# A change to a kernel

A Trainium2 kernel in Tile. Each change is traced through the code before it is run; then its result is given, and at the end why.

## The inputs

From the reference program:

~~~python
D_MODEL = 1024
BATCH = 1
SEQ = 512
DEPTH = 4
N_MIXERS = 3
N_MLA_LAYERS = (DEPTH + 2) // 3
N_SWA_LAYERS = (DEPTH + 1) // 3
N_FOX_LAYERS = DEPTH // 3
BLOCK = 128
NEG_INF = -1e30
RMS_EPS = 1e-6
LN_EPS = 1e-5
DEEPNORM_ALPHA = (2 * DEPTH) ** 0.25
DEEPNORM_BETA = (8 * DEPTH) ** -0.25
MLA_HEADS = 16
MLA_NOPE_DIM = 64
MLA_ROPE_DIM = 32
MLA_V_DIM = 64
MLA_Q_RANK = 384
MLA_KV_RANK = 256
ROPE_THETA = 10000.0
MLA_WIDTH = MLA_HEADS * MLA_V_DIM
MLA_IN = MLA_Q_RANK + MLA_KV_RANK + MLA_ROPE_DIM + MLA_WIDTH
SWA_Q_HEADS = 16
SWA_KV_HEADS = 4
SWA_GROUP = SWA_Q_HEADS // SWA_KV_HEADS
SWA_HEAD_DIM = 64
WINDOW = 128
SWA_WIDTH = SWA_Q_HEADS * SWA_HEAD_DIM
SWA_KV_WIDTH = SWA_KV_HEADS * SWA_HEAD_DIM
SWA_IN = 2 * SWA_WIDTH + 2 * SWA_KV_WIDTH
FOX_HEADS = 16
FOX_HEAD_DIM = 64
FOX_WIDTH = FOX_HEADS * FOX_HEAD_DIM
FOX_IN = 4 * FOX_WIDTH + FOX_HEADS
kernel_name = "hybrid_mla_swa_fox_deepnorm"
_drawn_inputs = setup_inputs
def setup_inputs(seed: int = 0) -> dict:
    key = jax.random.key(seed)
    ks = jax.random.split(key, 16)
    def nrm(k, shape, scale):
        return jax.random.normal(k, shape, jnp.float32) * scale
    return {
        "x": nrm(ks[0], (BATCH, SEQ, D_MODEL), 1.0),
        "ln_g": 1.0 + nrm(ks[1], (DEPTH, D_MODEL), 0.02),
        "ln_b": nrm(ks[2], (DEPTH, D_MODEL), 0.02),
        "mla_w_in": nrm(ks[3], (N_MLA_LAYERS, D_MODEL, MLA_IN), D_MODEL ** -0.5),
        "mla_q_norm": 1.0 + nrm(ks[4], (N_MLA_LAYERS, MLA_Q_RANK), 0.02),
        "mla_w_q_up": nrm(ks[5], (N_MLA_LAYERS, MLA_Q_RANK, MLA_HEADS * (MLA_NOPE_DIM + MLA_ROPE_DIM)), MLA_Q_RANK ** -0.5),
        "mla_kv_norm": 1.0 + nrm(ks[6], (N_MLA_LAYERS, MLA_KV_RANK), 0.02),
        "mla_w_kv_up": nrm(ks[7], (N_MLA_LAYERS, MLA_KV_RANK, MLA_HEADS * (MLA_NOPE_DIM + MLA_V_DIM)), MLA_KV_RANK ** -0.5),
        "mla_w_out": nrm(ks[8], (N_MLA_LAYERS, MLA_WIDTH, D_MODEL), DEEPNORM_BETA * MLA_WIDTH ** -0.5),
        "swa_w_in": nrm(ks[9], (N_SWA_LAYERS, D_MODEL, SWA_IN), D_MODEL ** -0.5),
        "swa_sinks": nrm(ks[10], (N_SWA_LAYERS, SWA_Q_HEADS), 0.5),
        "swa_w_out": nrm(ks[11], (N_SWA_LAYERS, SWA_WIDTH, D_MODEL), DEEPNORM_BETA * SWA_WIDTH ** -0.5),
        "fox_w_in": nrm(ks[12], (N_FOX_LAYERS, D_MODEL, FOX_IN), D_MODEL ** -0.5),
        "fox_b_f": jax.random.uniform(ks[13], (N_FOX_LAYERS, FOX_HEADS), jnp.float32, 1.0, 4.0),
        "fox_w_out": nrm(ks[14], (N_FOX_LAYERS, FOX_WIDTH, D_MODEL), DEEPNORM_BETA * FOX_WIDTH ** -0.5),
    }
def setup_inputs(seed=0):
    import zlib
    import numpy as np
    out = dict(_drawn_inputs(seed))
    spreads = {}
    factors = {'mla_q_norm': 8.0, 'mla_kv_norm': 8.0, 'swa_sinks': 8.0, 'fox_b_f': 2.877}
    for name, (base, spread) in spreads.items():
        noise = np.random.default_rng([zlib.crc32(name.encode()), seed]).standard_normal(out[name].shape)
        drawn = base * np.exp(spread * noise) if base else spread * noise
        out[name] = jnp.asarray(drawn.astype(out[name].dtype))
    for name, factor in factors.items():
        out[name] = (out[name] * factor).astype(out[name].dtype)
    return out
~~~

## The kernel

This version passes the check below. Parts that the changes do not touch are left out, as marked.

~~~python
import math
from contextlib import ExitStack
from itertools import chain, islice
import numpy as np
import concourse.bass as bass
import concourse.tile as tile
from concourse import mybir
from concourse._compat import with_exitstack
from concourse.masks import make_identity
F32 = mybir.dt.float32
F32R = mybir.dt.float32r
AF = mybir.ActivationFunctionType
ALU = mybir.AluOpType
PSUM = bass.MemoryType.PSUM
DRAM = bass.MemoryType.DRAM
D = 1024
S = 512
NT = S // 128
DEPTH = 4
H = 16
NP = H // 2
ALPHA = float((2 * DEPTH) ** 0.25)
LN_EPS = 1e-5
RMS_EPS = 1e-6
QR, KR = 384, 256
NEG = 1e30
DVE_LO = "O"
SUB = 1024
FOX_FIRST = (("K", 0), ("Q", 0), ("G", 0), ("K", 1), ("Q", 1), ("G", 1))
FOX_REST = (("Q", 2), ("K", 2), ("V", 1), ("Q", 3), ("K", 3), ("G", 2), ("Q", 4), ("K", 4), ("V", 2), ("G", 3), ("Q", 5), ("K", 5),
            ("G", 4), ("Q", 6), ("K", 6), ("G", 5), ("V", 3), ("Q", 7), ("K", 7), ("G", 6), ("G", 7))
def layer_units(kind):
    u = []
    if kind == 0:
        for t in range(3):
            u += [("T", t, 0, SUB), ("T", t, 1, SUB)]
        def V(qd):
            return [("V", qd, 0, 512)]
# ... lines 39 to 45 left out
    elif kind == 1:
        u += [("V", 0, 0, SUB), ("V", 0, 1, SUB), ("K", 0, 0, SUB), ("K", 1, 0, SUB), ("Q", 0, 0, SUB), ("G", 0, 0, SUB),
              ("Q", 1, 0, SUB)]
        for p in range(NP - 1):
            u.append(("G", p + 1, 0, SUB))
            if p + 2 < NP:
                u.append(("Q", p + 2, 0, SUB))
    else:
        u += [("V", 0, 0, SUB), ("V", 0, 1, SUB), ("F", 0, 0, SUB)]
        for n, a in FOX_FIRST + FOX_REST:
            u += [(n, a, 0, SUB), (n, a, 1, SUB)] if n == "V" else [(n, a, 0, SUB)]
    for t in range(2):
        u += [("O", t, s, SUB) for s in range(4)]
    return u
def all_units():
    out = []
    off = 0
    for layer in range(DEPTH):
        for (n, a, b, c) in layer_units(layer % 3):
            out.append(((layer, n, a, b), off, c))
            off += 128 * c
    return out, off
def pack_weights(inp):
    units, total = all_units()
    flat = np.zeros((total,), np.float32)
    def kblk(w, lo=0, hi=None):
        k = w.shape[0] // 128
        return w.reshape(k, 128, w.shape[1])[lo:hi].transpose(1, 0, 2).reshape(128, -1)
    for (layer, n, a, b), off, c in units:
        kind, j = layer % 3, layer // 3
        if kind == 0:
            w_in, w_out = inp["mla_w_in"][j], inp["mla_w_out"][j]
            if n == "T":
                ro = QR + KR
                kr = w_in[:, ro:ro + 32]
                ks = np.concatenate([kr[:, 16:], kr[:, :16]], 1)
                w = np.concatenate([w_in[:, :ro], kr, kr, ks, ks], 1)[:, a * 256:(a + 1) * 256]
                v = kblk(w, 4 * b, 4 * b + 4)
            elif n == "QK":
                wq = inp["mla_w_q_up"][j]
                wk = inp["mla_w_kv_up"][j].reshape(KR, H, 128)[:, 2 * a:2 * a + 2, :64].reshape(KR, 128)
                parts = []
                for h in (2 * a, 2 * a + 1):
                    wh = wq[:, h * 96:(h + 1) * 96]
                    nope, r1, r2 = wh[:, :64], wh[:, 64:80], wh[:, 80:96]
                    cols = [nope, r1, r2, r2, r1] if h % 2 == 0 else [r1, r2, r2, r1, nope]
                    parts.append(kblk(np.concatenate(cols, 1)))
                v = np.concatenate(parts + [kblk(wk)], 1)
            elif n == "V":
                wv = inp["mla_w_kv_up"][j].reshape(KR, H, 128)[:, 4 * a:4 * a + 4, 64:].reshape(KR, 256)
                v = kblk(wv)
            elif n == "G":
                g0 = QR + KR + 32
                v = kblk(w_in[:, g0 + a * 128:g0 + (a + 1) * 128])
        elif kind == 1:
# ... lines 101 to 103 left out
            elif n in ("K", "Q", "G"):
                g0 = {"Q": 0, "K": 1024, "G": 1536}[n]
                v = kblk(w_in[:, g0 + a * 128:g0 + (a + 1) * 128])
        else:
            w_in, w_out = inp["fox_w_in"][j], inp["fox_w_out"][j]
            if n == "V":
# ... lines 110 to 117 left out
def shape_consts():
    mask = np.zeros((128, S), np.float32)
    r = np.arange(128)
    mask[:, S - 128:] = np.where(r[None, :] <= r[:, None], 0.0, NEG)
    inv = (np.float32(10000.0) ** (-np.arange(0, 32, 2, dtype=np.float32) / np.float32(32))).astype(np.float32)
    ang = np.arange(S, dtype=np.float32)[:, None] * inv[None, :]
    cos, sin = np.cos(ang).astype(np.float32), np.sin(ang).astype(np.float32)
    c0 = -(96.0 ** -0.5)
# ... lines 126 to 131 left out
    slopes = 2.0 ** (-8.0 * np.arange(1, H + 1, dtype=np.float32) / H)
    dist = (r[:, None] + 128 - np.arange(256)[None, :]).astype(np.float32)
    ok = (dist >= 0) & (dist < 128)
    ali = np.where(ok[None], slopes[:, None, None].astype(np.float32) * dist[None], NEG).astype(np.float32)
    return {
        "mask": mask,
# ... lines 138 to 141 left out
class Net:
    def __init__(self, ctx, tc, t):
        self.tc, self.nc, self.t = tc, tc.nc, t
        nc = self.nc
        pool = lambda name, bufs, **k: ctx.enter_context(tc.tile_pool(name=name, bufs=bufs, **k))
# ... lines 147 to 154 left out
        self.p_p = pool("p", 2)
        self.p_g = pool("g", 4)
        self.p_o = pool("o", 2)
        self.p_hc = pool("hc", 1)
        self.p_cq = pool("cq", 1)
        self.p_s = pool("s", 6)
        self.p_st = pool("st", 2)
        self.ps_p = pool("ps_p", 3, space=PSUM)
# ... lines 163 to 165 left out
        self.dram = pool("dr", 1, space=DRAM)
        units, _ = all_units()
        self.units = units
        self.index = {u[0]: i for i, u in enumerate(units)}
        self.split_done = 0
        self.raw_done = 0
        self.raw, self.wh = {}, {}
        self.n = 0
        self.layer = 0
        self.tail_of = 0
        self.pending = []
        self.x_dram = self.dram.tile([NT, 128, D], F32, tag="xd", name="xd")
        self.c_dram = self.dram.tile([H, S], F32, tag="cd", name="cd")
        self.ident = self.const.tile([128, 128], F32, tag="ident", name="ident")
        make_identity(nc, self.ident)
        self.half = self.const.tile([128, 8], F32, tag="half", name="half")
        nc.vector.memset(self.half[:], -0.5)
    def nm(self, s):
        self.n += 1
        return f"{s}_{self.n}"
    def load_consts(self):
        nc, t = self.nc, self.t
        self.mask = self.const.tile([128, S], F32, tag="mask", name="mask")
        nc.sync.dma_start(self.mask[:], t["mask"])
        self.cs = self.const.tile([128, 2, S], F32, tag="cs", name="cs")
        nc.sync.dma_start(self.cs[:], t["cs"])
        self.gain = self.const.tile([128, 2, 5], F32, tag="gain", name="gain")
        nc.sync.dma_start(self.gain[:], t["gain"])
        self.sink = self.const.tile([128, H], F32, tag="sink", name="sink")
        nc.sync.dma_start(self.sink[:], t["sinks"][0:1, :].to_broadcast([128, H]))
        self.nsink = self.const.tile([128, H], F32, tag="nsink", name="nsink")
        nc.vector.tensor_scalar(self.nsink[:], self.sink[:], -1.0, None, op0=ALU.mult)
        self.bf = self.const.tile([H, 1], F32, tag="bf", name="bf")
        nc.sync.dma_start(self.bf[:], t["bf"])
    def _raw(self, i):
        while self.raw_done <= i and self.raw_done < len(self.units):
            k = self.raw_done
            _, off, c = self.units[k]
            r = self.p_wr.tile([128, SUB], F32, tag="wr", name=self.nm("wr"))
            self.nc.sync.dma_start(r[:, :c], self.t["w"][off:off + 128 * c].rearrange("(p n) -> p n", p=128))
            self.raw[k] = r
            self.raw_done += 1
    def _wtile(self, k):
        layer, name, a, b = self.units[k][0]
        if layer and name in "TV" and a == 0:
            pool, tag = ((self.p_qk, "qk"), (self.p_pt, "PT"))[b]
        elif name == "O" and a == 1 and b < 2:
            if b == 0:
                self.cq_w = self.p_cq.tile([128, 4, SUB], F32R, tag="cq", name=self.nm("wo"))
            return [self.cq_w[:, 2 * b + i, :] for i in range(2)]
        else:
            pool, tag = self.p_wh, "wh"
        return [pool.tile([128, SUB], F32R, tag=tag, name=self.nm("w")) for _ in range(2)]
    def _split(self, i):
        nc = self.nc
        while self.split_done <= i and self.split_done < len(self.units):
            k = self.split_done
            u = self.units[k][0]
            if u[0] > self.layer or (u[1] == "O" and u[2] == 1 and u[0] >= self.tail_of):
                return
            c = self.units[k][2]
            self._raw(k)
            w = self._wtile(k)
            r = self.raw.pop(k)
            nc.scalar.copy(w[0][:, :c], r[:, :c])
            eng = nc.vector if self.units[k][0][1] in DVE_LO else nc.gpsimd
            for a in range(0, c, 512):
                b = min(a + 512, c)
                eng.tensor_tensor(w[1][:, a:b], r[:, a:b], w[0][:, a:b].bitcast(F32), op=ALU.subtract)
            self.wh[k] = w
            self.split_done += 1
            self._raw(k + 2)
    def W(self, *key):
        i = self.index[key]
        self._split(i + 3)
        return self.wh[i]
    def mm(self, out, l, r, start, stop):
        self.nc.tensor.matmul(out, l, r, start=start, stop=stop)
    def lo(self, out, src, hi, eng=None):
        (eng or self.nc.vector).tensor_tensor(out, src, hi.bitcast(F32), op=ALU.subtract)
    def bank(self):
        return self.ps_p.tile([128, 512], F32, tag="pp", name=self.nm("pp"))
    def tproj_steps(self, w, off, nk, xh, xl, done, per=4):
        seq = [(0, 0, k) for k in range(nk)] + [(0, 1, k) for k in range(nk)] + [(1, 0, k) for k in range(nk)]
        w = w()
        ps = self.bank()
        for i, (wi, xi, k) in enumerate(seq):
            self.mm(ps[:], w[wi][:, off + k * 128:off + (k + 1) * 128], (xl if xi else xh)(k), i == 0, i == len(seq) - 1)
            if i % per == per - 1 and i + 1 < len(seq):
                yield
        done(ps)
        yield
    def xproj(self, key, done):
        return self.tproj_steps(lambda: self.W(*key), 0, 8, self.xh, self.xl, done)
    def run(self, *gens):
        for g in gens:
            for _ in g:
                pass
    def tokproj_steps(self, out, ws, n, lhs, tb, ks, start, stop, per=8):
        seq = [(k, a, b) for k in ks for (a, b) in ((0, 0), (1, 0), (0, 1))]
        for i, (k, a, b) in enumerate(seq):
            w, off = ws(k)
            self.mm(out, lhs(k, a, tb), w[b][:, off:off + n], start and i == 0, stop and i == len(seq) - 1)
            if i % per == per - 1:
                yield
    def x_transposes(self, xt, tb):
        nc = self.nc
        for g in range(2):
            ps = self.ps_t.tile([128, 512], F32, tag="pt", name=self.nm("pxt"))
# ... lines 275 to 279 left out
            hi = self.xT[:, 0, 4 * g:4 * g + 4, tb * 128:(tb + 1) * 128]
            lo = self.xT[:, 1, 4 * g:4 * g + 4, tb * 128:(tb + 1) * 128]
            nc.scalar.copy(hi, src)
            self.lo(lo, src, hi)
    def xh(self, k):
        return self.xT[:, 0, k, :]
    def xl(self, k):
        return self.xT[:, 1, k, :]
    def xblk(self, k, a, tb):
        return self.xT[:, a, k, tb * 128:(tb + 1) * 128]
    def gate_fin(self, ps):
        nc = self.nc
        g = self.p_g.tile([128, S], F32, tag="g", name=self.nm("g"))
        nc.scalar.activation(g[:], ps[:], AF.Tanh, scale=0.5)
        nc.vector.scalar_tensor_tensor(g[:], in0=g[:], scalar=1.0, in1=ps[:], op0=ALU.add, op1=ALU.mult)
        return g
    def gate(self, key, store, p):
        def done(ps):
            store[p] = self.gate_fin(ps)
        return self.xproj(key, done)
    def v_fin(self, v2, ps, tb):
        nc = self.nc
        src = ps.rearrange("p (h d) -> p h d", d=64)
        nc.scalar.activation(v2[:, tb, :, 0:64], src, AF.Copy, scale=0.5)
        nc.vector.scalar_tensor_tensor(v2[:, tb, :, 64:128], in0=src, scalar=0.5, in1=v2[:, tb, :, 0:64].bitcast(F32),
                                       op0=ALU.mult, op1=ALU.subtract)
    def vproj(self, keys, nk, lhs, store, qd, tbs=range(NT)):
        per = 4 if len(keys) == 2 else nk
        ps = None
        for tb in tbs:
            if tb == NT - 1:
                self.flush()
            ws = [self.W(*k) for k in keys]
            if qd not in store:
                store[qd] = self.p_vo.tile([128, NT, 4, 128], F32R, tag="vo", name=self.nm("v"))
            if tb % 2 == 0:
                ps = self.bank()
            out = ps[:, tb % 2 * 256:tb % 2 * 256 + 256]
            yield from self.tokproj_steps(out, lambda k: (ws[k // per], (k % per) * 256), 256, lhs, tb, range(nk), True, True,
                                            8 if nk == 8 else 6)
            self.v_fin(store[qd], out, tb)
        yield
    def softmax_tail(self, Ps, m, sums, h, sink=None):
        nc = self.nc
        if sink is not None:
            nc.vector.tensor_scalar(m[:], m[:], self.nsink[:, h:h + 1], None, op0=ALU.min)
        for v, c in Ps:
            nc.scalar.activation(v, v, AF.Exp, bias=m[:, c:c + 1], scale=-1.0, accum_out=sums[:, c:c + 1])
        if sink is not None:
            es = self.p_s.tile([128, NT], F32, tag="es", name=self.nm("es"))
            nc.scalar.activation(es[:], m[:], AF.Exp, bias=self.sink[:, h:h + 1], scale=1.0)
            nc.vector.tensor_tensor(sums[:], sums[:], es[:], op=ALU.add)
        rs = self.p_s.tile([128, NT], F32, tag="rs", name=self.nm("rs"))
# ... lines 333 to 338 left out
    def ptile(self, qb):
        return self.p_p.tile([128, 128 * (qb + 1)], F32, tag=f"P{qb}", name=self.nm("P"))
    def attn_s(self, h, st):
        env = {}
        def step(qb):
            if qb == 0:
                env["passes"] = st["passes"](h)
                env["bias"] = st["bias"](h)
                env["m"] = self.p_s.tile([128, NT], F32, tag="m", name=self.nm("m"))
                env["P"] = []
            n = 128 * (qb + 1)
            ps = self.ps_s.tile([128, 512], F32, tag="ss", name=self.nm("ss"))
            for i, (q, k) in enumerate(env["passes"]):
                self.mm(ps[:, :n], q[:, qb * 128:(qb + 1) * 128], k[:, :n], i == 0, i == len(env["passes"]) - 1)
            P = self.ptile(qb)
            env["bias"](qb, ps, P, env["m"])
            env["P"].append((P[:, :n], qb))
            if qb == NT - 1:
                sums = self.p_s.tile([128, NT], F32, tag="sm", name=self.nm("sm"))
# ... lines 358 to 360 left out
    CAUSAL_BANKS = ((0,), (1,), (2, 3))
    def pt_evac(self, ps, n):
        nc = self.nc
        pt = self.p_pt.tile([128, 2, 512], F32R, tag="PT", name=self.nm("PT"))
        nc.scalar.copy(pt[:, 0, :n], ps[:, :n])
        self.lo(pt[:, 1, :n], ps[:, :n], pt[:, 0, :n])
        return pt
    def attn_t(self, h, st):
        nc = self.nc
        def step(kbs):
            Ps = [v for v, _ in st["P"][h]]
            ps = self.ps_t.tile([128, 512], F32, tag="pt", name=self.nm("ptt"))
            c, locs = 0, []
            for kb in kbs:
                locs.append((kb, c))
                for qb in range(kb, NT):
                    nc.tensor.transpose(ps[:, c:c + 128], Ps[qb][:, kb * 128:(kb + 1) * 128], self.ident[:])
                    c += 128
            pt = self.pt_evac(ps, c)
            for kb, c0 in locs:
                st["PT"].setdefault(h, []).append((pt, c0, kb * 128, (NT - kb) * 128, kb))
        return [lambda k=k: step(k) for k in self.CAUSAL_BANKS]
    def attn_pv(self, h, st):
        nc = self.nc
        v2 = st["v2"](h)
        o_ps = self.ps_o.tile([128, 512], F32, tag="oo", name=self.nm("oo"))
        items = st["PT"].pop(h)
        nmm = 2 * len(items)
        i = 0
        for pt, c0, q0, n, kb in items:
            for a in range(2):
                self.mm(o_ps[:, q0:q0 + n], v2(kb), pt[:, a, c0:c0 + n], st["start"](kb) and a == 0, i == nmm - 1)
                i += 1
        p, odd = divmod(h, 2)
        if not odd:
            st["o"] = self.p_o.tile([128, S], F32, tag="o", name=self.nm("o"))
        o = st["o"]
        hc = self.p_hc.tile([128, S], F32, tag="hc", name=self.nm("hc"))
        a, b = (slice(64, 128), slice(0, 64)) if odd else (slice(0, 64), slice(64, 128))
        nc.scalar.copy(hc[a, :], o_ps[b, :])
        nc.vector.tensor_tensor(o[a, :], o_ps[a, :], hc[a, :], op=ALU.add)
        if odd:
            g = st["gate"].pop(p)
            if p % 2 == 0:
                st["oT"].append(self.p_vo.tile([128, 2, 2, S], F32R, tag="vo", name=self.nm("oT")))
            oT = st["oT"][-1]
            nc.gpsimd.tensor_tensor(o[:], o[:], g[:], op=ALU.mult)
            nc.scalar.copy(oT[:, p % 2, 0, :], o[:])
            self.lo(oT[:, p % 2, 1, :], o[:], oT[:, p % 2, 0, :], nc.gpsimd)
    def out_begin(self, layer, st):
        st["acc"] = {}
        st["stat"] = self.p_st.tile([128, NT, 2, 6], F32, tag="stat", name=self.nm("stat"))
        def steps():
            self.load_residual(layer, st)
            for tb in range(3):
                yield from self.out_mm(layer, st, 0, tb, list(range(6)), False)
            for tb in range(3):
                yield from self.out_mm(layer, st, 0, tb, [6], False)
            yield from self.out_mm(layer, st, 0, 3, list(range(7)), False)
            yield from self.out_mm(layer, st, 1, 0, list(range(6)), False)
        st["of"] = steps()
    def out_part(self, layer, st, n):
        if "of" not in st:
            self.out_begin(layer, st)
        yield from islice(st["of"], n)
    def out_mm(self, layer, st, half, tb, ks, stop):
        if (half, tb) not in st["acc"]:
            if (half, tb) in ((0, 3), (1, 0)):
                st["acc"][(half, tb)] = self.ps_s.tile([128, 512], F32, tag="ss", name=self.nm("po"))
            else:
                st["acc"][(half, tb)] = self.bank()
        out = st["acc"][(half, tb)][:]
        oT = st["oT"]
        return self.tokproj_steps(out, lambda k: (self.W(layer, "O", half, k // 2), (k % 2) * 512), 512,
                                  lambda k, a, b: oT[k // 2][:, k % 2, a, b * 128:(b + 1) * 128], tb, ks, ks[0] == 0, stop, 3)
    def out_res(self, layer, st, half, tb, out):
        nc = self.nc
        r = st["r"][tb][:, half * 512:(half + 1) * 512]
        nc.vector.scalar_tensor_tensor(r, in0=r, scalar=ALPHA, in1=out, op0=ALU.mult, op1=ALU.add)
        nc.vector.bn_stats(st["stat"][:, tb, half, :], r)
    def load_residual(self, layer, st):
        nc = self.nc
        st["r"] = []
        for tb in range(NT):
            r = self.p_kk.tile([128, D], F32, tag="kk", name=self.nm("r"))
            src = self.t["x"][tb * 128:(tb + 1) * 128, :] if layer == 0 else self.x_dram[tb]
            nc.sync.dma_start(r[:], src)
            st["r"].append(r)
    def load_gb(self, layer, st):
        nc = self.nc
        gb = []
        for n in ("ln_g", "ln_b"):
            for c in range(0, D, 512):
                r = self.ptile(3) if n == "ln_g" else self.p_o.tile([128, 512], F32, tag="o", name=self.nm(n))
                nc.sync.dma_start(r[:], self.t[n][layer:layer + 1, c:c + 512].to_broadcast([128, 512]))
                gb.append(r)
        st["gb"] = gb
    def layernorm(self, layer, st, tb):
        nc = self.nc
        r = st["r"][tb]
        mv = self.p_s.tile([128, 2], F32, tag="mv", name=self.nm("mv"))
        rstd = self.p_s.tile([128, 1], F32, tag="ve", name=self.nm("ve"))
        with self.tc.high_priority():
            nc.vector.bn_aggr(mv[:], st["stat"][:, tb].rearrange("p a b -> p (a b)"))
            nc.vector.tensor_scalar(rstd[:], mv[:, 1:2], LN_EPS, None, op0=ALU.add)
            nc.gpsimd.tensor_tensor(rstd[:], rstd[:], self.half[:, 0:1], op=ALU.pow)
        halves = [r[:, c * 512:(c + 1) * 512] for c in range(2)]
        for c, v in enumerate(halves):
            nc.vector.scalar_tensor_tensor(v, in0=v, scalar=mv[:, 0:1], in1=st["gb"][c][:], op0=ALU.subtract, op1=ALU.mult)
        for c, v in enumerate(halves):
            nc.vector.scalar_tensor_tensor(v, in0=v, scalar=rstd[:], in1=st["gb"][2 + c][:], op0=ALU.mult, op1=ALU.add)
        dst = self.t["out"][tb * 128:(tb + 1) * 128, :] if layer == DEPTH - 1 else self.x_dram[tb]
        nc.sync.dma_start(dst, r[:])
    def run_heads(self, layer, st, fills):
        st["P"], st["PT"], st["oT"] = {}, {}, []
        for f in st["s_fn"](0, st):
            f()
        for h in range(H - 2):
            sn, tn = st["s_fn"](h + 1, st), st["t_fn"](h, st)
            slots = [sn[:2], sn[2:3], sn[3:]] + [[t] for t in tn] + [[], [lambda: self.attn_pv(h, st)]]
            gens, total = fills[h]
            n, done = len(slots), 0
            gen = chain.from_iterable(gens)
            for i, sl in enumerate(slots):
                for f in sl:
                    f()
                want = (total * (i + 1) + n - 1) // n
                while done < want:
                    next(gen, None)
                    done += 1
            self.run(gen)
        with self.tc.manual_schedule(engines={mybir.EngineType.PE}):
            self.tail(layer, st)
    def tail(self, layer, st):
        h = H - 2
        self.tail_of = layer + 1
        sn, tn, tl = st["s_fn"](h + 1, st), st["t_fn"](h, st), st["t_fn"](h + 1, st)
        f = lambda n: [lambda: self.run(self.out_part(layer, st, n))]
        seq = sn[:2] + tn[:1] + sn[2:3] + tn[1:2] + sn[3:] + tn[2:] + f(4) + [lambda: self.attn_pv(h, st)] + f(6)
        seq += tl[:1] + f(1) + tl[1:] + f(3) + [lambda: self.attn_pv(h + 1, st)] + f(99)
        for s in seq:
            s()
        self.finish(layer, st)
    def finish(self, layer, st):
# ... lines 505 to 507 left out
        self.layer = layer + 1
        for tb in range(NT):
            self.run(self.out_mm(layer, st, 0, tb, [7], True))
            self.out_res(layer, st, 0, tb, st["acc"][(0, tb)][:])
        if not last:
            self.new_xT()
        for tb in range(NT):
            self.run(self.out_mm(layer, st, 1, tb, list(range(8)) if tb else [6, 7], True))
            self.out_res(layer, st, 1, tb, st["acc"][(1, tb)][:])
            self.layernorm(layer, st, tb)
            if tb and not last:
                self.x_transposes(st["r"][tb - 1], tb - 1)
        if not last:
            self.pending.append(lambda: self.x_transposes(st["r"][NT - 1], NT - 1))
    def flush(self):
        while self.pending:
            self.pending.pop(0)()
    def new_xT(self):
        self.xT = self.p_xT.tile([128, 2, 8, S], F32R, tag="xT", name=self.nm("xT"))
    def mla(self, layer):
        nc = self.nc
        j = layer // 3
        st = {"gate": {}, "outs": None}
        krt = self.p_g.tile([128, NT, 2, 64], F32, tag="g", name=self.nm("krt"))
        nc.sync.dma_start(krt[:], self.t["krt"])
        cqk = [self.p_kk.tile([128, 1024], F32, tag="kk", name=self.nm("cqk")) for _ in range(NT)]
        ssq = self.p_s.tile([128, 4, NT], F32, tag="ssq", name=self.nm("ssq"))
        pieces = {0: [(0, 256, 0)], 1: [(0, 128, 1), (128, 128, 2)], 2: [(0, 128, 3)]}
        for t in range(3):
            ws = [self.W(layer, "T", t, 0), self.W(layer, "T", t, 1)]
            for tp in range(2):
                ps = self.bank()
                for i in range(2):
                    tb = 2 * tp + i
                    if tb == NT - 1:
                        self.flush()
                    out = ps[:, i * 256:(i + 1) * 256]
                    self.run(self.tokproj_steps(out, lambda k: (ws[k // 4], (k % 4) * 256), 256, self.xblk, tb, range(8), True, True))
                    nc.vector.tensor_copy(cqk[tb][:, t * 256:(t + 1) * 256], out)
                    for o, n, c in pieces[t]:
                        jk = self.p_hc.tile([128, S], F32, tag="hc", name=self.nm("jk"))
                        nc.scalar.activation(jk[:, :n], out[:, o:o + n], AF.Square, accum_out=ssq[:, c, tb:tb + 1])
        rr = self.p_s.tile([128, NT, 2], F32, tag="rr", name=self.nm("rr"))
        for tb in range(NT):
            for a, n in ((0, QR), (1, KR)):
                v = rr[:, tb, a:a + 1]
                nc.vector.tensor_tensor(v, ssq[:, 2 * a, tb:tb + 1], ssq[:, 2 * a + 1, tb:tb + 1], op=ALU.add)
                nc.vector.tensor_scalar(v, v, 1.0 / n, RMS_EPS, op0=ALU.mult, op1=ALU.add)
            with self.tc.high_priority():
                nc.gpsimd.tensor_tensor(rr[:, tb, :], rr[:, tb, :], self.half[:, :2], op=ALU.pow)
            x = cqk[tb]
            nc.vector.tensor_scalar(x[:, :QR], x[:, :QR], rr[:, tb, 0:1], None, op0=ALU.mult)
            nc.vector.tensor_scalar(x[:, QR:QR + KR], x[:, QR:QR + KR], rr[:, tb, 1:2], None, op0=ALU.mult)
            a, b = x[:, 640:704], x[:, 704:768]
            nc.vector.tensor_tensor(a, a, krt[:, tb, 0, :], op=ALU.mult)
            nc.vector.tensor_tensor(b, b, krt[:, tb, 1, :], op=ALU.mult)
            nc.vector.tensor_tensor(a, a, b, op=ALU.add)
        for p in range(2):
            self.run(self.gate((layer, "G", p, 0), st["gate"], p))
        cT = self.p_cq.tile([128, 2, 5, S], F32R, tag="cq", name=self.nm("cT"))
        for c in range(5):
            ps = self.ps_t.tile([128, 512], F32, tag="pt", name=self.nm("pc"))
            for tb in range(NT):
                nc.tensor.transpose(ps[:, tb * 128:(tb + 1) * 128], cqk[tb][:, c * 128:(c + 1) * 128], self.ident[:])
            g = self.gain[:, j, c:c + 1]
            nc.scalar.activation(cT[:, 0, c, :], ps[:], AF.Copy, scale=g)
            nc.vector.scalar_tensor_tensor(cT[:, 1, c, :], in0=ps[:], scalar=g, in1=cT[:, 0, c, :].bitcast(F32),
                                           op0=ALU.mult, op1=ALU.subtract)
        ps = self.ps_t.tile([128, 512], F32, tag="pt", name=self.nm("pkr"))
        for tb in range(NT):
            nc.tensor.transpose(ps[:64, tb * 128:(tb + 1) * 128], cqk[tb][:, 640:704], self.ident[:])
        kt = [[self.p_kk.tile([128, 2, S], F32R, tag="kk", name=self.nm("kt")) for _ in range(2)] for _ in range(2)]
        for odd in range(2):
            rows = slice(0, 64) if odd else slice(64, 128)
            for b in range(2):
                nc.scalar.copy(kt[odd][b][rows, 0, :], ps[:64, :])
                nc.vector.tensor_copy(kt[odd][b][rows, 1, :], ps[:64, :])
        krh = self.p_g.tile([128, S], F32, tag="g", name=self.nm("krh"))
        nc.vector.tensor_tensor(krh[:64, :], ps[:64, :], kt[1][0][0:64, 0, :].bitcast(F32), op=ALU.subtract)
        for odd in range(2):
            rows = slice(0, 64) if odd else slice(64, 128)
            for b in range(2):
                nc.vector.tensor_copy(kt[odd][b][rows, 1, :], krh[:64, :])
        cqh, cql = (lambda k: cT[:, 0, k, :]), (lambda k: cT[:, 1, k, :])
        ckh, ckl = (lambda k: cT[:, 0, 3 + k, :]), (lambda k: cT[:, 1, 3 + k, :])
        qt = {}
        def kproj(p):
            def done(ps):
                for odd in range(2):
                    rows = slice(64, 128) if odd else slice(0, 64)
                    t = kt[odd][p % 2]
                    nc.scalar.copy(t[rows, 0, :], ps[rows, :])
                    self.lo(t[rows, 1, :], ps[rows, :], t[rows, 0, :])
            return self.tproj_steps(lambda: self.W(layer, "QK", p, 0), 768, 2, ckh, ckl, done, 3)
        def qproj(h):
            p, odd = divmod(h, 2)
            def done(ps):
                nc.vector.tensor_tensor(ps[:], ps[:], self.cs[:, odd, :], op=ALU.mult)
                t = self.p_qk.tile([128, 2, S], F32R, tag="qk", name=self.nm("q"))
                nc.scalar.copy(t[:, 0, :], ps[:])
                self.lo(t[:, 1, :], ps[:], t[:, 0, :])
                qt[h] = t
            return self.tproj_steps(lambda: self.W(layer, "QK", p, 0), 384 * odd, 3, cqh, cql, done, 3)
        def passes(h):
            p, odd = divmod(h, 2)
            q, k = qt.pop(h), kt[odd][p % 2]
            return [(q[:, 0, :], k[:, 0, :]), (q[:, 0, :], k[:, 1, :]), (q[:, 1, :], k[:, 0, :])]
        def bias(h):
            def f(qb, ps, P, m):
                n = 128 * (qb + 1)
                nc.vector.tensor_tensor_reduce(out=P[:, :n], in0=ps[:, :n], in1=self.mask[:, S - n:], scale=1.0, scalar=3e38,
                                               op0=ALU.add, op1=ALU.min, accum_out=m[:, qb:qb + 1])
            return f
        vs = {}
        vlhs = lambda k, a, tb: cT[:, a, 3 + k, tb * 128:(tb + 1) * 128]
        vp = lambda qd, tbs=range(NT): self.vproj([(layer, "V", qd, 0)], 2, vlhs, vs, qd, tbs)
        gp = lambda p: self.gate((layer, "G", p, 0), st["gate"], p)
        st.update(passes=passes, bias=bias, start=lambda kb: kb == 0, s_fn=self.attn_s, t_fn=self.attn_t,
                  v2=lambda h: (lambda kb: vs[h // 4][:, kb, h % 4, :]))
        self.run(kproj(0), qproj(0), qproj(1), vp(0))
        fills = []
        op = lambda n: self.out_part(layer, st, n)
        for p in range(NP - 1):
            g = gp(p + 2) if p + 2 < NP else iter(())
            fills.append(([kproj(p + 1), qproj(2 * p + 2), islice(g, 3)], 8))
            fills.append(([qproj(2 * p + 3)] + ([vp((p + 1) // 2)] if p % 2 else []) + [g], 11 if p % 2 else 6))
        fills[12] = (fills[12][0] + [op(4)], 9)
        fills[13] = (fills[13][0] + [op(6)], 9)
        self.run_heads(layer, st, fills)
    def swa(self, layer):
        nc = self.nc
        st = {"gate": {}, "outs": None}
        ali = self.p_cq.tile([128, H, 256], F32, tag="cq", name=self.nm("ali"))
        nc.sync.dma_start(ali[:], self.t["alibi"])
        vs = {}
        self.run(self.vproj([(layer, "V", 0, 0), (layer, "V", 0, 1)], 8, self.xblk, vs, 0))
        kt = {}
        self.run(self.kproj((layer, "K", 0, 0), kt, 0), self.kproj((layer, "K", 1, 0), kt, 1))
        qt = {}
        qp = lambda p: self.qproj((layer, "Q", p, 0), qt, p)
        gp = lambda p: self.gate((layer, "G", p, 0), st["gate"], p)
        def s_fn(h, st):
            env = {}
            kv = h // 4
            def step(qb):
                if qb == 0:
                    env["m"] = self.p_s.tile([128, NT], F32, tag="m", name=self.nm("m"))
                    env["passes"] = self.stacked_passes(qt, *kt[kv // 2], h, kv % 2)
                    if h % 2 == 1:
                        qt.pop(h // 2)
                    env["P"] = []
                if qb % 2 == 0:
                    env["ps"] = self.ps_s.tile([128, 2, 256], F32, tag="ss", name=self.nm("ss"))
                ps, m, pss = env["ps"], env["m"], env["passes"]
                P = self.ptile(qb)
                k0, n = (0, 128) if qb == 0 else ((qb - 1) * 128, 256)
                for a, (q, k) in enumerate(pss):
                    self.mm(ps[:, qb % 2, 256 - n:], q[:, qb * 128:(qb + 1) * 128], k[:, k0:k0 + n], a == 0, a == len(pss) - 1)
                nc.vector.tensor_tensor_reduce(out=P[:, :n], in0=ps[:, qb % 2, 256 - n:], in1=ali[:, h, 256 - n:],
                                               scale=1.0, scalar=3e38, op0=ALU.add, op1=ALU.min,
                                               accum_out=m[:, qb:qb + 1])
                env["P"].append((P[:, :n], qb))
                if qb == NT - 1:
                    sums = self.p_s.tile([128, NT], F32, tag="sm", name=self.nm("sm"))
                    self.softmax_tail(env["P"], m, sums, h, sink=True)
                    st["P"][h] = env["P"]
            return [lambda qb=qb: step(qb) for qb in range(NT)]
        def t_fn(h, st):
            def step(kbs):
                Ps = [v for v, _ in st["P"][h]]
                blk = lambda qb, own: Ps[qb][:, -128:] if own else Ps[qb][:, :128]
                ps = self.ps_t.tile([128, 512], F32, tag="pt", name=self.nm("ptt"))
                c, locs = 0, []
# ... lines 681 to 687 left out
                for kb, c0 in locs:
                    st["PT"].setdefault(h, []).append((pt, c0, kb * 128, min(256, (NT - kb) * 128), kb))
                if len(st["PT"][h]) == NT:
                    a = st["PT"][h]
                    st["PT"][h] = [a[0], a[2], a[1], a[3]]
            return [lambda k=k: step(k) for k in ((0, 1), (2, 3))]
        st.update(start=lambda kb: kb == 0, s_fn=s_fn, t_fn=t_fn, v2=lambda h: (lambda kb: vs[0][:, kb, h // 4, :]))
        self.run(qp(0), gp(0), qp(1))
        fills = []
        for p in range(NP - 1):
            fills.append(([gp(p + 1)], 6))
            fills.append(([qp(p + 2)] if p + 2 < NP else [self.out_part(layer, st, 6)], 6))
        self.run_heads(layer, st, fills)
    def k_fin(self, ps):
        nc = self.nc
        kl = self.p_kk.tile([128, 2, S], F32R, tag="kk", name=self.nm("kl"))
        kd = self.p_kk.tile([128, 2, S], F32R, tag="kk", name=self.nm("kd"))
        nc.scalar.copy(kl[:, 0, :], ps[:])
        self.lo(kl[:, 1, :], ps[:], kl[:, 0, :])
        for odd in range(2):
            rows = slice(64 * odd, 64 * odd + 64)
            for half in range(2):
                nc.sync.dma_start(kd[64 * half:64 * half + 64, odd, :].bitcast(F32), kl[rows, 0, :].bitcast(F32))
        return kd, kl
    def kproj(self, key, store, p):
        def done(ps):
            store[p] = self.k_fin(ps)
        return self.xproj(key, done)
    def qproj(self, key, store, p):
        nc = self.nc
        def done(ps):
            t = self.p_qk.tile([128, 2, S], F32R, tag="qk", name=self.nm("q"))
            for odd in range(2):
                own = slice(64 * odd, 64 * odd + 64)
                oth = slice(64 - 64 * odd, 128 - 64 * odd)
                nc.scalar.activation(t[own, odd, :], ps[own, :], AF.Copy, scale=-0.125)
                nc.vector.scalar_tensor_tensor(t[oth, odd, :], in0=ps[own, :], scalar=-0.125, in1=t[own, odd, :].bitcast(F32),
                                               op0=ALU.mult, op1=ALU.subtract)
            store[p] = t
        return self.xproj(key, done)
    def stacked_passes(self, qt, kd, kl, h, kside):
        odd = h % 2
        q = qt[h // 2][:, odd, :]
        rows = slice(64 * odd, 64 * odd + 64)
        if odd == kside:
            return [(q, kd[:, kside, :]), (q[rows], kl[rows, 1, :])]
        return [(q, kd[:, kside, :]), (q[rows], kl[rows, 1, :])]
    def fox(self, layer):
        nc = self.nc
        st = {"gate": {}, "outs": None}
        vs, qt, kt = {}, {}, {}
        vp = lambda qd, tbs=range(NT): self.vproj([(layer, "V", qd, 0), (layer, "V", qd, 1)], 8, self.xblk, vs, qd, tbs)
        env = {}
        self.run(vp(0), self.xproj((layer, "F", 0, 0), lambda ps: env.update(ps=ps)))
        ps = env["ps"]
        z = self.p_g.tile([H, S], F32, tag="g", name=self.nm("z"))
        e = self.p_g.tile([H, S], F32, tag="g", name=self.nm("e"))
# ... lines 745 to 750 left out
        cum = self.p_g.tile([H, S], F32, tag="g", name=self.nm("cum"))
# ... lines 752 to 754 left out
        cb = self.p_cq.tile([128, 2, 2, S], F32, tag="cq", name=self.nm("cb"))
        def load_c(h):
            b = h % 2
            nc.sync.dma_start(cb[:, b, 0, :], self.c_dram[h:h + 1, :].to_broadcast([128, S]))
            v = lambda i: cb[:, b, i, :].rearrange("p (a n) -> p a n", n=128)
            nc.gpsimd.tensor_tensor(v(1), v(0), self.mask[:, S - 128:].unsqueeze(1).to_broadcast([128, NT, 128]), op=ALU.add)
        def bias(h):
            load_c(h)
            b = h % 2
            def f(qb, ps, P, m):
                n = 128 * qb
                if qb:
                    nc.vector.tensor_tensor_reduce(out=P[:, :n], in0=ps[:, :n], in1=cb[:, b, 0, :n], scale=1.0, scalar=3e38,
                                                   op0=ALU.add, op1=ALU.min, accum_out=m[:, qb:qb + 1])
                nc.vector.tensor_tensor_reduce(out=P[:, n:n + 128], in0=ps[:, n:n + 128], in1=cb[:, b, 1, n:n + 128], scale=1.0,
                                               scalar=(m[:, qb:qb + 1] if qb else 3e38), op0=ALU.add, op1=ALU.min,
                                               accum_out=m[:, qb:qb + 1])
            return f
        def passes(h):
            p, odd = divmod(h, 2)
            r = self.stacked_passes(qt, kt[p][0], kt[p][1], h, odd)
            if odd:
                qt.pop(p), kt.pop(p)
            return r
# ... lines 779 to 781 left out
        st.update(passes=passes, bias=bias, start=lambda kb: kb == 0, s_fn=self.attn_s, t_fn=self.attn_t,
                  v2=lambda h: (lambda kb: vs[h // 4][:, kb, h % 4, :]))
# ... lines 784 to 786 left out
        fills = [([islice(rest, 12)], 12) for _ in range(H - 4)]
# ... lines 788 to 790 left out
def trunk(ctx, tc, t):
# ... lines 792 to 794 left out
    for tb in range(NT):
        r = net.p_kk.tile([128, D], F32, tag="kk", name=net.nm("x0"))
# ... lines 797 to 801 left out
    for tb in range(NT):
        net.x_transposes(x0[tb], tb)
    for layer in range(DEPTH):
        (net.mla, net.swa, net.fox)[layer % 3](layer)
def kernel(**inputs):
# ... lines 807 to 809 left out
    nm = inp["mla_q_norm"].shape[0]
# ... lines 811 to 824 left out
    for k, v in arrays.items():
        t[k] = nc.dram_tensor(f"in_{k}", v.shape, mybir.dt.from_np(v.dtype), kind="ExternalInput").ap()
        feed[f"in_{k}"] = v
    t["out"] = nc.dram_tensor("out", (S, D), F32, kind="ExternalOutput").ap()
# ... lines 829 to 833 left out
~~~

## The check

Each version is built for the chip and then run in the instruction-level simulator with its race detector on. The run must end, and the outputs must be finite and agree with the reference within bounds. A version can fail by a data race, a semaphore race, a deadlock, NaN or inf, wrong values, a read of memory that it has not written, or a refusal by the build. The simulator fills memory that was never written with NaN and refuses most reads of bytes that still belong to an earlier tile. Tile gives a tile its slot at its first write; tiles of one tag take their slots in the order in which the code first writes them, while other ready work may be reordered; a deadlock over slots is found when the kernel is built.

## Change 1, to the kernel above

~~~diff
--- before.py
+++ after.py
@@ -26,6 +26,7 @@
 NEG = 1e30
 DVE_LO = "O"
 SUB = 1024
+T_ORDER = (((0, 0), (0, 1)), ((1, 0), (1, 1)), ((0, 2), (1, 2)), ((2, 0), (2, 1)), ((0, 3), (1, 3)), ((2, 2), (2, 3)))
 FOX_FIRST = (("K", 0), ("Q", 0), ("G", 0), ("K", 1), ("Q", 1), ("G", 1))
 FOX_REST = (("Q", 2), ("K", 2), ("V", 1), ("Q", 3), ("K", 3), ("G", 2), ("Q", 4), ("K", 4), ("V", 2), ("G", 3), ("Q", 5), ("K", 5),
             ("G", 4), ("Q", 6), ("K", 6), ("G", 5), ("V", 3), ("Q", 7), ("K", 7), ("G", 6), ("G", 7))
@@ -173,6 +174,7 @@
         self.n = 0
         self.layer = 0
         self.tail_of = 0
+        self.hold = len(units)
         self.pending = []
         self.x_dram = self.dram.tile([NT, 128, D], F32, tag="xd", name="xd")
         self.c_dram = self.dram.tile([H, S], F32, tag="cd", name="cd")
@@ -237,7 +239,7 @@
             self._raw(k + 2)
     def W(self, *key):
         i = self.index[key]
-        self._split(i + 3)
+        self._split(max(i, min(i + 3, self.hold)))
         return self.wh[i]
     def mm(self, out, l, r, start, stop):
         self.nc.tensor.matmul(out, l, r, start=start, stop=stop)
@@ -533,35 +535,40 @@
         cqk = [self.p_kk.tile([128, 1024], F32, tag="kk", name=self.nm("cqk")) for _ in range(NT)]
         ssq = self.p_s.tile([128, 4, NT], F32, tag="ssq", name=self.nm("ssq"))
         pieces = {0: [(0, 256, 0)], 1: [(0, 128, 1), (128, 128, 2)], 2: [(0, 128, 3)]}
-        for t in range(3):
+        rr = self.p_s.tile([128, NT, 2], F32, tag="rr", name=self.nm("rr"))
+        def t_block(t, tb, out):
             ws = [self.W(layer, "T", t, 0), self.W(layer, "T", t, 1)]
-            for tp in range(2):
-                ps = self.bank()
-                for i in range(2):
-                    tb = 2 * tp + i
-                    if tb == NT - 1:
-                        self.flush()
-                    out = ps[:, i * 256:(i + 1) * 256]
-                    self.run(self.tokproj_steps(out, lambda k: (ws[k // 4], (k % 4) * 256), 256, self.xblk, tb, range(8), True, True))
-                    nc.vector.tensor_copy(cqk[tb][:, t * 256:(t + 1) * 256], out)
-                    for o, n, c in pieces[t]:
-                        jk = self.p_hc.tile([128, S], F32, tag="hc", name=self.nm("jk"))
-                        nc.scalar.activation(jk[:, :n], out[:, o:o + n], AF.Square, accum_out=ssq[:, c, tb:tb + 1])
-        rr = self.p_s.tile([128, NT, 2], F32, tag="rr", name=self.nm("rr"))
-        for tb in range(NT):
+            self.run(self.tokproj_steps(out, lambda k: (ws[k // 4], (k % 4) * 256), 256, self.xblk, tb, range(8), True, True))
+            nc.vector.tensor_copy(cqk[tb][:, t * 256:(t + 1) * 256], out)
+            for o, n, c in pieces[t]:
+                jk = self.ptile(1 + tb % 2)
+                nc.scalar.activation(jk[:, :n], out[:, o:o + n], AF.Square, accum_out=ssq[:, c, tb:tb + 1])
+        def t_norm(tb):
+            x = cqk[tb]
             for a, n in ((0, QR), (1, KR)):
                 v = rr[:, tb, a:a + 1]
                 nc.vector.tensor_tensor(v, ssq[:, 2 * a, tb:tb + 1], ssq[:, 2 * a + 1, tb:tb + 1], op=ALU.add)
                 nc.vector.tensor_scalar(v, v, 1.0 / n, RMS_EPS, op0=ALU.mult, op1=ALU.add)
             with self.tc.high_priority():
                 nc.gpsimd.tensor_tensor(rr[:, tb, :], rr[:, tb, :], self.half[:, :2], op=ALU.pow)
-            x = cqk[tb]
+            nc.vector.tensor_scalar(x[:, QR:QR + KR], x[:, QR:QR + KR], rr[:, tb, 1:2], None, op0=ALU.mult)
             nc.vector.tensor_scalar(x[:, :QR], x[:, :QR], rr[:, tb, 0:1], None, op0=ALU.mult)
-            nc.vector.tensor_scalar(x[:, QR:QR + KR], x[:, QR:QR + KR], rr[:, tb, 1:2], None, op0=ALU.mult)
             a, b = x[:, 640:704], x[:, 704:768]
             nc.vector.tensor_tensor(a, a, krt[:, tb, 0, :], op=ALU.mult)
             nc.vector.tensor_tensor(b, b, krt[:, tb, 1, :], op=ALU.mult)
             nc.vector.tensor_tensor(a, a, b, op=ALU.add)
+        self.hold = self.index[(layer, "T", 2, 1)]
+        for pair in T_ORDER:
+            ps = self.bank()
+            if pair[0] == (2, 2):
+                self.hold = len(self.units)
+            if pair[0] == (0, NT - 1):
+                self.flush()
+            for i, (t, tb) in enumerate(pair):
+                t_block(t, tb, ps[:, i * 256:(i + 1) * 256])
+            for t, tb in pair:
+                if t == 2:
+                    t_norm(tb)
         for p in range(2):
             self.run(self.gate((layer, "G", p, 0), st["gate"], p))
         cT = self.p_cq.tile([128, 2, 5, S], F32R, tag="cq", name=self.nm("cT"))
~~~

### Trace

1. Hunks in order.
 - `T_ORDER`: six pairs of (t, tb).
 - `self.hold = len(units)`: Python state only.
 - `W`: the lookahead is now `max(i, min(i + 3, self.hold))`. It touches tags "wh", "qk", "PT", "cq" and "wr".
 - `mla`: the loop over t, then tb becomes `t_block` called by `T_ORDER`. PSUM tag "pp", one bank per pair. The junk tile moves from "hc" to `self.ptile(1 + tb % 2)` (tags P1, P2).
 - `t_norm(tb)`: the normalisation, called per block after its t = 2 part, with the two scalings swapped. `hold` is set, then reset at (2, 2); `flush` runs before (0, 3).

2. Junk tile. `ptile(1)` has 256 fp32 columns and `ptile(2)` has 384. The widest piece is `(0, 256, 0)`, so `jk[:, :n]` with n = 256 just fits P1. ScalarE reads PSUM and writes SBUF, which is legal. No one reads `jk`. Closed.

3. Are the `ssq` columns written before `t_norm`? For tb = 0: c0 in pair 1, c1 and c2 in pair 2, c3 in pair 4, then `t_norm(0)`. For tb = 2: c0, c1 and c2 in pair 3, c3 in pair 6. For tb = 3: pair 5, then pair 6. The columns `x[:, 640:704]` and `704:768` come from t = 2, copied before `t_norm`. `rr` is allocated ahead of use. The two scalings cover disjoint columns, so the swap changes nothing. Closed.

4. PSUM groups. Pair (0,2),(1,2) puts two finished groups side by side in one bank. The second group's start flag clears the bank's written bits, not its data, as the Trainium skill's PSUM page says, and the first group has already had its last matmul. "pp" has 3 buffers, and each bank's readers come before the third following bank. Closed.

5. `flush` and tb 3. The first access to `xblk` at tb = 3 is pair 5, and `pair[0] == (0, NT - 1)` flushes before it. The pending transposes write xT there. Closed.

6. `W` and lookahead. With base index 0 in layer 0, the T units are 0..5 and `hold` = 5. `W(T,0,0)` splits up to 3, and `W(T,0,1)` up to 4. `W(T,1,0)` has i = 2 and min(5, 5) = 5, so all six units are split by pair 2. An index is always covered because of `max(i, ...)`. No KeyError. Closed for names, but how many weight tiles are live at once?

7. Lifetimes in layer 0. `_wtile` says `if layer and name in "TV" and a == 0`; with layer 0 this is false, so every T unit takes `pool, tag = self.p_wh, "wh"`, two tiles each. Tiles 1-4 are T0, 5-8 are T1, 9-12 are T2 (9 is T2's first high half). Before, T0's last reader came before T1's first, so later units could take its slots. Now:
 - pair 1 reads T0; pair 2 reads T1; pair 3 reads both;
 - pair 4, (2,0),(2,1), reads T2, tiles 9-12;
 - pair 5, (0,3),(1,3), reads T0 and T1 again, tiles 1-8.
 So tiles 1-8 are not released until pair 5, while pair 4 needs 9-12. Program order wants 12 "wh" slots. In layer 3, T0 sits in "qk" and "PT", and only 8 are wanted.

8. How many slots has "wh"? The line creating `p_wh` is left out. A lower limit on the use is visible: `out_begin` reads O half 0 units 0..2 for tb 0..2, then unit 3, then units 0..3 for tb 3, so 8 tiles are live there and the passing code suits 8. Can it be 12? A floor on the other pools, in bytes per partition:
 - xT [2, 8, 512] fp32: 32768.
 - "vo": 8192 each; at the last heads `vs[3]` and four `oT` are live, so 5: 40960.
 - "kk": four residuals (or four cqk): 16384.
 - "cq": cT 2 x 5 x 512 x 4 = 20480.
 - P0..P3 with 2 buffers: 2 x 5120 = 10240.
 - g 4 x 2048 = 8192; o 4096; hc 2048.
 - "PT": three tiles of one head before `attn_pv` pops them: 12288.
 - "qk": two tiles for T0 of layer 3: 8192.
 - mask, cs and ident: 2048 + 4096 + 512 = 6656.
 - "wr": at least one 4096.
 Sum: 32768 + 40960 = 73728; +16384 = 90112; +20480 = 110592; +10240 = 120832; +14336 = 135168; +12288 = 147456; +8192 = 155648; +6656 = 162304; +4096 = 166400.
 Twelve "wh" tiles add 49152: 215552 bytes. The Trainium skill's SBUF page gives about 208 KiB usable, 212992. Even with single-buffered streams and no small tiles counted, 12 do not fit. The passing kernel fits, so "wh" has fewer than 12; with realistic "wr" and "kk" depths it is near 8.

9. Could the scheduler run pair 5 before pair 4 and so free T0? Pair 5 writes the fifth "pp" tile and pair 4 the fourth. Tiles of one tag are first written in code order, so the fifth bank cannot be first written before the fourth. The fourth bank's first write is the (2,0) matmul at k = 0, reading tile 9. With 8 "wh" slots, tile 9's first write, `nc.scalar.copy(w[0][:, :c], r[:, :c])`, waits for the release of tile 1. Tile 1's release waits for (0,3) in pair 5, pair 5 waits for pair 4's bank, and pair 4 waits for tile 9. The cycle is closed. With 9 to 11 slots the first matmul could start and pair 5 might be pulled ahead, so only there would the outcome hang on scheduling freedom.

10. Does `hold` help? It stops units beyond T2 from taking "wh" slots. It neither moves T0 to another tag nor shortens its life. `max(i, ...)` still demands T2 at pair 4.

11. Remaining place: layer 3. T1 and T2 take 8 "wh" tiles, with T0 in "qk" and "PT"; that fits the 8-slot reading, which suggests the new order was sized for this layer. Layer 0 meets the problem first.

12. Weighing. Values, PSUM groups and scratch shapes all close. The one fault is slot demand in layer 0: twelve weight tiles live, more than the space sum leaves room for, in a cycle with the in-order bank tag. The build should find it as a slot deadlock. The remaining doubt is the unseen buffer count in the 9 to 11 range.

Verdict before the run: it deadlocks (chance of passing: 10 in 100).

### Result

The version deadlocked.

~~~text
DeadlockException: Deadlock detected!
Tile w_36_241 (needed by I-243, InstTensorCopy from kernel.py::232) is waiting for a slot of tag 'wh' of pool 'wh' (bufs=8); all of that tag's slots are held by w_24_213, w_25_214, w_27_220, w_28_221, w_30_227, w_31_228, w_33_234, w_34_235.
Tile wr_44_308 (needed by I-309, InstDMACopy from kernel.py::207) is waiting for a slot of tag 'wr' of pool 'wr' (bufs=3); all of that tag's slots are held by wr_32_232, wr_35_239, wr_38_246.
If the tiles on a line above must be live at the same time, raise bufs= for their tag or give some of them another tag.
  line 836, in kernel: with tile.TileContext(nc, schedule_with_timeline_sim=True) as tc:
~~~

## Trying a fix

Steps 7 to 9 found it: w_24 to w_34 are the eight "wh" tiles of layer 0's T0 and T1, bufs=8, and w_36 is T2's first. wr_44 waits behind them. T0 needs another tag, as in layer 3: "qk" and "PT", idle so early.

~~~diff
--- before.py
+++ after.py
@@ -210,5 +210,5 @@
     def _wtile(self, k):
         layer, name, a, b = self.units[k][0]
-        if layer and name in "TV" and a == 0:
+        if (layer or name == "T") and name in "TV" and a == 0:
             pool, tag = ((self.p_qk, "qk"), (self.p_pt, "PT"))[b]
         elif name == "O" and a == 1 and b < 2:
~~~

T0 takes two "qk" and two "PT" slots, so T1 and T2 need exactly eight "wh" slots, and pair 4 no longer waits for pair 5. Layer 0's V stays in "wh". Tile sizes match those tags, so no space is added. T0 ends at pair 5, before the first q or PT tile. The new order in layer 3, which the build had not reached, and left-out start-up lines are the remaining risk. Chance of passing: 88 in 100.

The patched version passed the check.

The run confirms that T0 in `qk` and `PT` leaves layer 0 enough `wh` slots, and that layer 3 builds and runs in the new order; the patched version was not run on a chip. The patch cures the fault and keeps the whole change. It gives up only the free `qk` and `PT` slots that T0 now holds until the fifth pair. That those tags were idle at start-up rested partly on left-out lines. Whether the `hold` lines are needed was not tested alone.

## Why change 1 failed

The rule that decides the case, that tiles of one tag are first written in code order, is stated in the check. It keeps the fifth pair's bank behind the fourth's. That a slot is released only after its tile's last reader is how Tile releases tiles, which the check does not spell out. Before the change `for t in range(3)` protected the same `_wtile` line: T0's last read came before T2's first.

On a chip. The build stops while the instructions are being ordered, so no program exists and nothing reaches a chip.

The trace in hindsight. The real cause was reached; steps 7 and 9 decided it. The byte sum recounts to 166400, plus 49152 is 215552, above 212992.

Step 8 rested on the left-out line that creates `p_wh`; its inference of fewer than twelve, near eight, is settled by `bufs=8`. The doubt about 9 to 11 slots in steps 9 and 12 is thereby moot; what those counts would do is not run. Step 11's reading of layer 3 is supported: the patched version passes with T0 placed in layer 0 as it is there.

To carry over. When a change reorders loops so that earlier weight tiles are read again after later ones, count the tiles of that tag live at once in every layer, since a placement branch such as `if layer` can make the first layer need more slots. Then check whether an in-order tag, here the PSUM banks, stops the releasing reads from going first.
